# A change to a kernel

A Trainium2 kernel in raw Bass for eight cores. Each change is traced through the code before it is run; then its result is given, and at the end why.

## The inputs

From the reference program:

~~~python
D_MODEL = 1024
BATCH = 8
SEQ = 2048
DEPTH = 1
DEC_BATCH = 16
DEC_SEQ = 2048
MIX_WIDTH = D_MODEL
RET_WIDTH = MIX_WIDTH // 2
SSM_WIDTH = MIX_WIDTH - RET_WIDTH
RET_HEADS = 4
RET_HEAD_DIM = RET_WIDTH // RET_HEADS
RET_CHUNK = 128
ROPE_BASE = 10000.0
SSM_GROUP = 16
SSM_GROUPS = SSM_WIDTH // SSM_GROUP
SSM_STATE = 64
DT_MIN = 1e-3
DT_MAX = 1e-1
D_FF = 2816
CONV_WIDTH = 3
EPS = 1e-6
IN_WIDTH = 4 * RET_WIDTH + SSM_WIDTH
def setup_inputs(seed: int = 0) -> dict:
    key = jax.random.key(seed)
    ks = jax.random.split(key, 24)
    f32 = jnp.float32
    nrm = lambda k, s, sc: jax.random.normal(k, s, f32) * sc
    n_idx = jnp.arange(SSM_STATE, dtype=f32)
    sdir = (DEPTH, 2, SSM_GROUPS)
    return {
        "x_prompt": jax.random.normal(ks[0], (BATCH, SEQ, D_MODEL), f32),
        "x_sample": jax.random.normal(ks[1], (DEC_BATCH, DEC_SEQ, D_MODEL), f32),
        "norm_mix": 1.0 + nrm(ks[2], (DEPTH, D_MODEL), 0.02),
        "w_in": nrm(ks[3], (DEPTH, D_MODEL, IN_WIDTH), D_MODEL ** -0.5),
        "ret_gn_gain": 1.0 + nrm(ks[4], (DEPTH, RET_WIDTH), 0.02),
        "s5_lambda_re": -0.5 + nrm(ks[5], sdir + (SSM_STATE,), 0.01),
        "s5_lambda_im": math.pi * n_idx + nrm(ks[6], sdir + (SSM_STATE,), 0.01),
        "s5_log_dt": jax.random.uniform(ks[7], sdir, f32, math.log(DT_MIN), math.log(DT_MAX)),
        "s5_B_re": nrm(ks[8], sdir + (SSM_STATE, SSM_GROUP), (2 * SSM_GROUP) ** -0.5),
        "s5_B_im": nrm(ks[9], sdir + (SSM_STATE, SSM_GROUP), (2 * SSM_GROUP) ** -0.5),
        "s5_C_re": nrm(ks[10], sdir + (SSM_GROUP, SSM_STATE), SSM_STATE ** -0.5),
        "s5_C_im": nrm(ks[11], sdir + (SSM_GROUP, SSM_STATE), SSM_STATE ** -0.5),
        "s5_D": nrm(ks[12], (DEPTH, SSM_WIDTH), 1.0),
        "s5_glu_w": nrm(ks[13], (DEPTH, SSM_WIDTH, SSM_WIDTH), SSM_WIDTH ** -0.5),
        "s5_glu_b": nrm(ks[14], (DEPTH, SSM_WIDTH), 0.01),
        "w_out": nrm(ks[15], (DEPTH, MIX_WIDTH, D_MODEL), MIX_WIDTH ** -0.5),
        "norm_ffn": 1.0 + nrm(ks[16], (DEPTH, D_MODEL), 0.02),
        "w_up": nrm(ks[17], (DEPTH, D_MODEL, 2 * D_FF), D_MODEL ** -0.5),
        "conv_w": nrm(ks[18], (DEPTH, CONV_WIDTH, 2 * D_FF), CONV_WIDTH ** -0.5),
        "conv_b": nrm(ks[19], (DEPTH, 2 * D_FF), 0.01),
        "w_down": nrm(ks[20], (DEPTH, D_FF, D_MODEL), D_FF ** -0.5),
        "norm_final": 1.0 + nrm(ks[21], (D_MODEL,), 0.02),
    }
~~~

## The kernel

This version passes the check below. Parts that the changes do not touch are left out, as marked.

~~~python
import math
import contextlib
import numpy as np
import concourse.bass as bass
import concourse.mybir as mybir
from concourse.alu_op_type import AluOpType as ALU
from concourse.bass_utils import run_bass_kernel_spmd
F32 = mybir.dt.float32
BF16 = mybir.dt.bfloat16
AF = mybir.ActivationFunctionType
EPS = 1e-6
L = 2048
DM = 1024
NSEQ = 3
NCORES = 8
DFF = 2816
NCT = 22
LN_G = [math.log(1.0 - 2.0 ** (-5.0 - h)) for h in range(4)]
G256 = [math.exp(256.0 * lg) for lg in LN_G]
LNSC = math.log(128.0 ** -0.5)
TWO_PI = 2.0 * math.pi
MAGIC = 12582912.0
SIN_SCALE = 6.283185
WIN_COLS = 3584
WIN = 410
WINDOWS = [(a, min(a + WIN, L)) for a in range(0, L, WIN)]
GROUPS = [(0, 1), (2, 3), (4,)]
TILES = [range(0, 6), range(6, 12), range(12, 16)]
RING = 1024
NPAIR = NCT // 2
NWU = 3
SCAN = [("in", j) for j in range(1, 8)] + [("across", j) for j in range(1, 16)] + [("carry", j) for j in range(7)]
SCAN_AT = {0: [2] * 4 + [1] * 16,
# ... lines 34 to 37 left out
FS_AT = {(3, 14): 0, (3, 15): 1, (3, 17): 2, (3, 18): 3, (4, 2): 4, (4, 3): 5, (4, 4): 6, (4, 5): 7}
class Sig:
    def __init__(self, nc, st, name, counts, step=1):
        self.sem = st.enter_context(nc.semaphore(name))
        self.name = name
        self.step = step
        self.n = 0
        self.old = counts.get(name)
        self.now = {}
        counts[name] = self.now
    def __call__(self, *key):
        self.n += self.step
        self.now[key] = self.n
        return self.sem, self.step
    def __getitem__(self, key):
        if not isinstance(key, tuple):
            key = (key,)
        if self.old is None:
            return self.sem, 1
        return self.sem, self.old[key]
class Mem:
    def __init__(self, big, cap):
        self.big = big
        self.cap = cap
        self.top = 0
        self.hw = 0
    def alloc(self, nbytes, dt=BF16, pattern=None, **kw):
        nbytes = (nbytes + 63) // 64 * 64
        off = self.top
        self.top += nbytes
        self.hw = max(self.hw, self.top)
        assert self.top <= self.cap, ("SBUF overflow", self.top, self.cap)
        ap = self.big[:, off // 2:(off + nbytes) // 2]
        if dt is F32:
            ap = ap.bitcast(F32)
        if pattern is not None:
            ap = ap.rearrange(pattern, **kw)
        return ap
def emit(nc, counts):
    def din(name, shape, dt=F32):
        return nc.dram_tensor(name, list(shape), dt, kind="ExternalInput").ap()
    x_d = din("x", [NSEQ, L, DM])
    y_d = nc.dram_tensor("y", [NSEQ, L, DM], F32, kind="ExternalOutput").ap()
# ... lines 81 to 100 left out
    wI = nc.dram_tensor("wI_s", [128, 8 * WIN_COLS], BF16).ap()
    wG = nc.dram_tensor("wG_s", [512, 512], BF16).ap()
    wO = nc.dram_tensor("wO_s", [DM, DM], BF16).ap()
    wU = nc.dram_tensor("wU_s", [128, NPAIR * 4096], BF16).ap()
    wD = nc.dram_tensor("wD_s", [DFF, DM], BF16).ap()
    x1_d = nc.dram_tensor("x1_s", [NSEQ, L, DM], F32).ap()
    s5taps = nc.dram_tensor("s5taps_s", [16, 32 * 496], BF16).ap()
    s5sum = nc.dram_tensor("s5sum_s", [128, 16384], BF16).ap()
    s5far = nc.dram_tensor("s5far_s", [128, 16384], BF16).ap()
    CAP = 207 * 1024
    with contextlib.ExitStack() as st:
        big = st.enter_context(nc.sbuf_tensor("big", [128, CAP // 2], BF16))
        ph = [st.enter_context(nc.psum_tensor("ph%d" % i, [128, 1024], F32)) for i in range(4)]
        M = Mem(big, CAP)
        def sig(name, step=1):
            return Sig(nc, st, name, counts, step)
        def pbf(i):
            return ph[i // 2][:, i % 2 * 512:(i % 2 + 1) * 512]
        def pbb(i):
            return pbf(i).bitcast(BF16)
        H0, H1 = slice(0, 64), slice(64, 128)
        ident = M.alloc(256)
        identc = M.alloc(256)
        identn = M.alloc(256)
        onesm = M.alloc(256)
        COS = M.alloc(4096)
        SINS = M.alloc(4096)
        Dm = M.alloc(4 * 384 * 4, F32, "p (h n) -> p h n", h=4)
        XI = M.alloc(4096, F32, "p (h n) -> p h n", h=4)
        ZFB = M.alloc(64, F32)
        cst = M.alloc(128, F32)
        gain = M.alloc(64, F32)
        glub = M.alloc(64, F32)
        cw = M.alloc(44 * 3 * 4, F32)[:, 0:132].rearrange("p (c k) -> p c k", k=3)
        cb = M.alloc(44 * 4, F32)
        MPr = M.alloc(9 * 128, F32, "p (q g) -> p q g", q=9)
        MPB = M.alloc(9 * 256, F32, "p (q r g) -> p q r g", q=9, r=2)
        stat = M.alloc(6 * 16 * 4, F32, "p (a i) -> p a i", a=6)
        MBASE = M.top
        def at(kb, nbytes, dt=BF16, pattern=None, **kw):
            M.top = MBASE + int(kb * 1024)
            return M.alloc(nbytes, dt, pattern, **kw)
        CE, CLSC, CMH = 0, 1, 2
        cvals = {CE: EPS, CLSC: LNSC, CMH: -0.5}
        for h in range(4):
            cvals[4 + h] = LN_G[h]
            cvals[8 + h] = 255.0 * LN_G[h] + LNSC
            cvals[12 + h] = 127.0 * LN_G[h] + LNSC
            cvals[16 + h] = 128.0 * LN_G[h] + LNSC
        M.top = MBASE
        identf = M.alloc(512, F32)
        pidx = M.alloc(64, F32)
        hi = M.alloc(64, F32)
        imod = M.alloc(64, F32)
        invf = M.alloc(64, F32)
        sgn = M.alloc(64, F32)
        nd = M.alloc(384 * 4, F32)
        nidx = M.alloc(1024, F32)
        sm = {}
# ... lines 160 to 166 left out
        EB = [M.alloc(2048, F32, "p (g t) -> p g t", g=32) for _ in range(2)]
        EC = [M.alloc(2048, F32, "p (g t) -> p g t", g=32) for _ in range(2)]
# ... lines 169 to 183 left out
        FB = [M.alloc(8192, BF16, "p (r m) -> p r m", r=2) for _ in range(2)]
        FC = [M.alloc(16384, F32, "p (r m) -> p r m", r=2) for _ in range(2)]
# ... lines 186 to 189 left out
        V = at(32, 16384, BF16, "p (i c) -> p i c", i=16)
# ... lines 191 to 193 left out
        UJ = at(48, 16384, BF16, "p (k g m) -> p k g m", k=2, g=32)
# ... lines 195 to 197 left out
        NX = 4
        AHEAD = 2
# ... lines 200 to 206 left out
        M.top = MBASE + 120 * 1024
        wq = [M.alloc(4096, BF16, "p (k n) -> p k n", k=8) for _ in range(2)]
        wg = M.alloc(2048, BF16, "p (k n) -> p k n", k=8)
        qT = M.alloc(4096)
        kT = M.alloc(4096)
        qf = M.alloc(4096)
        qb = M.alloc(4096)
# ... lines 214 to 219 left out
        Sm = M.alloc(8192, BF16, "p (c a n) -> p c a n", c=8, a=2)
# ... lines 221 to 225 left out
        WX = at(48, 32 * 384 * 2, BF16, "p (g m) -> p g m", g=32)
        YJ = at(128.5, 16384, BF16, "p (t c) -> p t c", t=16)
# ... lines 228 to 241 left out
        M.top = MBASE + 160 * 1024 + 512
        acc = [[M.alloc(WIN * 4, F32) for vg in range(2)] for sl in range(2)]
        glb = [M.alloc(WIN * 4, F32) for _ in range(2)]
        M.top = MBASE + 170 * 1024 + 512
        yo = [M.alloc(4096, F32) for _ in range(2)]
        junk3 = M.alloc(2048)
        c_cst, c_pool, c_et = sig("c_cst"), sig("c_pool"), sig("c_et")
        c_dve, c_act = sig("c_dve"), sig("c_act")
# ... lines 250 to 256 left out
        g_eps = sig("g_eps")
        a_ss, g_rs, v_hb, p_tr, a_hT, v_hT = sig("a_ss"), sig("g_rs"), sig("v_hb"), sig("p_tr"), sig("a_hT"), sig("v_hT")
        l_wv, p_v, a_V, v_V = sig("l_wv", 16), sig("p_v"), sig("a_V"), sig("v_V")
        l_wu, p_u, a_UJ, v_UJ = sig("l_wu", 16), sig("p_u"), sig("a_UJ"), sig("v_UJ")
        p_tru, a_Ub, v_Ub = sig("p_tru"), sig("a_Ub"), sig("v_Ub")
        l_ws, p_sum, a_Sx, v_Sx = [sig("l_ws%d" % i, 16) for i in range(2)], sig("p_sum"), sig("a_Sx"), sig("v_Sx")
        l_wq, l_wg = [sig("l_wq0", 16), sig("l_wq1", 16)], sig("l_wg", 16)
        p_grp, a_gs, v_r, g_rot, g_qf, g_qb = sig("p_grp"), sig("a_gs"), sig("v_r"), sig("g_rot"), sig("g_qf"), sig("g_qb")
        p_trk, a_K, p_kv, v_R, a_Rbf = sig("p_trk"), sig("a_K"), sig("p_kv"), sig("v_R"), sig("a_Rbf")
        p_sc, v_Sm, p_o, a_sq, p_mean = sig("p_sc"), sig("v_Sm"), sig("p_o"), sig("a_sq"), sig("p_mean")
        a_oln, a_ors, v_on, g_mixr, v_scan = sig("a_oln"), sig("a_ors"), sig("v_on"), sig("g_mixr"), sig("v_scan")
        g_fz, a_Fs, l_wx, l_wf = sig("g_fz"), sig("a_Fs"), sig("l_wx", 16), [sig("l_wf%d" % i, 16) for i in range(2)]
        p_y, a_YJ, v_YJ, p_try, a_yg = sig("p_y"), sig("a_YJ"), sig("v_YJ"), sig("p_try"), sig("a_yg")
        l_gluw, p_glu, a_gt, g_mixs, v_mixs = sig("l_gluw", 16), sig("p_glu"), sig("a_gt"), sig("g_mixs"), sig("v_mixs")
        l_wo, l_nf, l_xr = sig("l_wo", 16), sig("l_nf", 16), [sig("l_xr%d" % i, 16) for i in range(2)]
        p_op, v_x1, a_ss2, g_rs2, v_hb2 = sig("p_op"), sig("v_x1"), sig("a_ss2"), sig("g_rs2"), sig("v_hb2")
        p_tr2, a_h2T, st_x1 = sig("p_tr2"), sig("a_h2T"), [sig("st_x1%d" % i, 16) for i in range(3)]
        l_wup, l_wdn, l_nfb = [sig("l_wup%d" % i, 16) for i in range(NWU)], sig("l_wdn", 16), sig("l_nfb", 16)
        p_z, a_z, v_c1, v_c2 = sig("p_z"), sig("a_z"), sig("v_c1"), sig("v_c2")
        a_gl, g_aT, p_dn, v_x2, l_x1 = sig("a_gl"), sig("g_aT"), sig("p_dn"), sig("v_x2"), [sig("l_x1%d" % i, 16) for i in range(3)]
        a_ss3, g_rs3, v_yo, st_y = sig("a_ss3"), sig("g_rs3"), sig("v_yo"), [sig("st_y%d" % i, 16) for i in range(2)]
        UNIT_V, UNIT_U = 20480, 24576
        def unit_q(which, h):
            return (which * 4 + h) * 2048
        def unit_g(h):
            return 16384 + h * 1024
        def wI_unit(off, ncols):
            return wI[:, off:off + 8 * ncols].rearrange("p (k c) -> p k c", k=8)
        def w_in_cols(c0, ncols):
            return w_in_d.rearrange("(k p) c -> p k c", p=128)[:, :, c0:c0 + ncols]
        def done_by(a, v, n):
            return a if n % 2 == 0 else v
# ... lines 289 to 318 left out
        def sp_norm_ahead(sync, s):
            if s > 0:
                sync.wait_ge(*p_z[s - 1, GROUPS[-1][-1], NCT - 1, 1])
            for i in range(NX):
                sync.dma_start(out=xt[i], in_=x_d[s, i * 128:(i + 1) * 128, :]).then_inc(*l_xt[i](s, i))
                if i == 0:
                    sync.dma_start(out=nmixb, in_=nmix_d.partition_broadcast(128)).then_inc(*l_nm(s))
            if s > 0:
                sync.wait_ge(*g_aT[s - 1, GROUPS[-1][-1], NCT - 1])
            else:
                sync.wait_ge(*cv_v[0])
            sync.dma_start(out=wv, in_=wI_unit(UNIT_V, 512)).then_inc(*l_wv(s))
# ... lines 331 to 358 left out
        def sp_heads(sync, s):
            for h in range(1, 4):
                load_head(sync, s, h, "g")
                load_head(sync, s, h, "k")
                load_head(sync, s, h, "q")
# ... lines 364 to 392 left out
        def load_wup(sync, s, gi, cp):
            n = gi * NPAIR + cp
            if n >= NWU:
                pg, pc = divmod(n - NWU, NPAIR)
                sync.wait_ge(*p_z[s, GROUPS[pg][-1], pc * 2 + 1, 1])
            elif s == 0 and n == 0:
                sync.wait_ge(*cv_up[NPAIR - 1, 1])
            sync.dma_start(out=wup[n % NWU].rearrange("p k v n -> p (k v n)"), in_=wU[:, cp * 4096:(cp + 1) * 4096]).then_inc(*l_wup[n % NWU](s, n))
# ... lines 401 to 403 left out
            def load_x1(i):
                if i >= 3:
                    sync.wait_ge(*v_yo[s, i - 3])
                else:
                    sync.wait_ge(*st_x1[15 % 3][s, 15])
                    sync.wait_ge(*st_x1[14 % 3][s, 14])
                    sync.wait_ge(*st_x1[13 % 3][s, 13])
                sync.dma_start(out=x1[i % 3], in_=x1_d[s, i * 128:(i + 1) * 128, :]).then_inc(*l_x1[i % 3](s, i))
            def store_y(gi):
                for i in TILES[gi]:
                    sync.wait_ge(*v_yo[s, i])
                    sync.dma_start(out=y_d[s, i * 128:(i + 1) * 128, :], in_=yo[i % 2]).then_inc(*st_y[i % 2](s, i))
                    if i + 3 < 16:
                        load_x1(i + 3)
# ... lines 418 to 434 left out
        def pool_program(gpsimd):
# ... lines 436 to 442 left out
            gpsimd.iota(out=pidx[:, 0:1], pattern=[[0, 1]], base=0, channel_multiplier=1, allow_small_or_imprecise_dtypes=True).then_inc(*c_pool("pidx"))
            gpsimd.iota(out=lidx, pattern=[[1, 2048]], base=0, channel_multiplier=0, allow_small_or_imprecise_dtypes=True).then_inc(*c_pool("lidx"))
            gpsimd.iota(out=nd, pattern=[[1, 384]], base=-128, channel_multiplier=-1, allow_small_or_imprecise_dtypes=True).then_inc(*c_pool("nd"))
            gpsimd.iota(out=nidx, pattern=[[1, 256]], base=0, channel_multiplier=0, allow_small_or_imprecise_dtypes=True).then_inc(*c_pool("nidx"))
            gpsimd.dma_start(out=wI_unit(UNIT_V, 512), in_=w_in_cols(2560, 512)).then_inc(*cv_v(0))
            gpsimd.dma_start(out=wI_unit(UNIT_U, 512), in_=w_in_cols(3072, 512)).then_inc(*cv_u(0))
# ... lines 449 to 478 left out
        def rstd(gpsimd, squares, done, a, i):
            gpsimd.wait_ge(*squares)
            gpsimd.tensor_single_scalar(out=stat[:, a, i:i + 1], in_=stat[:, a, i:i + 1], scalar=EPS, op=ALU.add).then_inc(*g_eps(a, g_eps.n))
            gpsimd.wait_ge(g_eps.sem, g_eps.n)
            gpsimd.tensor_tensor(out=stat[:, a + 1, i:i + 1], in0=stat[:, a, i:i + 1], in1=cst[:, CMH:CMH + 1], op=ALU.pow).then_inc(*done)
        def convert_wup(gpsimd, cp, vg):
            dst = wU[:, cp * 4096:(cp + 1) * 4096].rearrange("p (k v n) -> p k v n", k=8, v=2)[:, :, vg, :]
            src = w_up_d.rearrange("(k p) n -> p k n", p=128)[:, :, vg * DFF + cp * 256:vg * DFF + (cp + 1) * 256]
            gpsimd.dma_start(out=dst, in_=src).then_inc(*cv_up(cp, vg))
# ... lines 488 to 502 left out
        def pool_rot(gpsimd, s, h, n):
# ... lines 504 to 508 left out
            if h > 0 and which:
                gpsimd.wait_ge(*v_Sm[s, h - 1, ui * 2 + 1])
            if h > 0 and not which:
                gpsimd.wait_ge(*p_o[s, h - 1, ui * 2 + 1])
            gpsimd.tensor_tensor(out=dst[:, tsl], in0=r1[rr], in1=r2[rr], op=ALU.add).then_inc(*g_rot(s, h, which, ui))
            if not which:
                q3 = qT[:, tsl].rearrange("p (j n) -> p j n", j=2)
                gpsimd.wait_ge(*g_rot[s, h, which, ui])
                gpsimd.tensor_tensor(out=qf[:, tsl].rearrange("p (j n) -> p j n", j=2), in0=q3,
                                     in1=XI[:, h, :].unsqueeze(1).to_broadcast([128, 2, 256]), op=ALU.mult).then_inc(*g_qf(s, h, ui))
                gpsimd.tensor_tensor(out=qb[:, tsl].rearrange("p (j n) -> p j n", j=2), in0=q3,
                                     in1=XI[:, h, ::-1].unsqueeze(1).to_broadcast([128, 2, 256]), op=ALU.mult).then_inc(*g_qb(s, h, ui))
        def pool_glu(gpsimd, s):
            gpsimd.wait_ge(*p_grp[s, 3, 19])
# ... lines 523 to 555 left out
        def act_program(scalar):
            act_setup(scalar)
            for s in range(NSEQ):
                act_norm(scalar, s)
                act_u(scalar, s)
                act_heads(scalar, s)
                act_s5out(scalar, s)
                act_outproj(scalar, s)
                act_ffn(scalar, s)
        def act_setup(scalar):
            scalar.wait_ge(*c_dve["imod"])
            scalar.activation(out=invf[:, 0:1], in_=imod[:, 0:1], func=AF.Exp, scale=-math.log(10000.0) / 64.0).then_inc(*c_act("invf"))
            scalar.wait_ge(*l_small["dt"][0])
            scalar.activation(out=sm["dt"], in_=sm["dt"], func=AF.Exp).then_inc(*c_act("dt"))
            scalar.wait_ge(*c_pool["nidx"])
            scalar.wait_ge(*c_cst[19])
            scalar.activation(out=nd, in_=nd, func=AF.Abs).then_inc(*c_act("nd"))
            scalar.wait_ge(*c_act["nd"])
            for h in range(4):
                scalar.activation(out=Dm[:, h, :], in_=nd, func=AF.Exp, scale=LN_G[h], bias=cst[:, CLSC:CLSC + 1]).then_inc(*c_act("Dm", h))
                scalar.activation(out=XI[:, h, :], in_=nidx, func=AF.Exp, scale=LN_G[h], bias=cst[:, 4 + h:5 + h]).then_inc(*c_act("XI", h))
                for a in range(2):
                    fb, bb = (8 + h, CLSC) if a == 0 else (12 + h, 16 + h)
                    scalar.activation(out=ZFB[:, h * 4 + a:h * 4 + a + 1], in_=pidx[:, 0:1], func=AF.Exp, scale=-LN_G[h], bias=cst[:, fb:fb + 1]).then_inc(*c_act("ZF", h, a))
                    scalar.activation(out=ZFB[:, h * 4 + 2 + a:h * 4 + 3 + a], in_=pidx[:, 0:1], func=AF.Exp, scale=LN_G[h], bias=cst[:, bb:bb + 1]).then_inc(*c_act("ZB", h, a))
            for k in ("sin", "cos"):
                scalar.wait_ge(*c_dve[k + "_arg"])
                scalar.activation(out=ta if k == "sin" else tb_, in_=ta if k == "sin" else tb_, func=AF.Sin, scale=SIN_SCALE).then_inc(*c_act(k))
            for q in range(4):
                for b in range(4):
                    scalar.wait_ge(*p_sT[q, b])
                    if q >= 2 and b == 0:
                        scalar.wait_ge(*st_sum[q % 2][q - 2])
                    scalar.activation(out=stgB[q % 2][:, b * 1024:(b + 1) * 1024], in_=pbb(b), func=AF.Copy).then_inc(*a_sT(q, b))
            for q in range(4):
                for r in range(2):
                    scalar.wait_ge(*c_dve["C", q, r])
                    if q >= 2 and r == 0:
                        scalar.wait_ge(*st_far[q % 2][q - 2])
                    scalar.activation(out=stgC[q % 2][:, r, :], in_=FC[q % 2][:, r, :], func=AF.Copy).then_inc(*a_far(q, r))
                for gl in range(8):
                    g = q * 8 + gl
                    scalar.wait_ge(*p_tap[g])
                    scalar.activation(out=taps[0:16, g, :], in_=pbf(4 + g % 4)[0:16, 0:496], func=AF.Copy).then_inc(*a_tap(g))
        def act_sq(scalar, s, i):
            scalar.wait_ge(*l_xt[i % NX][s, i])
            if i > 0:
                scalar.wait_ge(*a_ss[s, i - 1])
            elif s > 0:
                scalar.wait_ge(*g_aT[s - 1, GROUPS[-1][-1], NCT - 1])
            scalar.activation(out=junk, in_=xt[i % NX], func=AF.Square, scale=1.0 / 32.0, accum_out=stat[:, 0, i:i + 1]).then_inc(*a_ss(s, i))
        def act_norm(scalar, s):
            for i in range(18):
                if (AHEAD if s > 0 else 0) <= i < 16:
                    act_sq(scalar, s, i)
                if i >= 2 and i % 2 == 0:
                    t = i - 2
                    scalar.wait_ge(*p_tr[s, t])
                    scalar.activation(out=hT[:, :, t * 128:(t + 1) * 128], in_=pbb(t % 2).rearrange("p (k t) -> p k t", k=8), func=AF.Copy).then_inc(*a_hT(s, t))
                if i >= 3 and i % 2 == 1:
                    t = i - 3
                    scalar.wait_ge(*p_v[s, t])
                    scalar.activation(out=V[:, t, :], in_=pbf(2 + t % 2), func=AF.Copy).then_inc(*a_V(s, t))
        def act_u(scalar, s):
            for t in range(0, 16, 2):
                scalar.wait_ge(*p_u[s, t])
                scalar.activation(out=UJ[:, t // 8, :, (t % 8) * 16:(t % 8 + 1) * 16], in_=pbf(4 + t % 4).rearrange("p (g c) -> p g c", g=32), func=AF.Copy).then_inc(*a_UJ(s, t))
                if t >= 10:
                    act_ub(scalar, s, t - 10)
# ... lines 625 to 628 left out
            for b in range(16):
                scalar.wait_ge(*p_sum[s, b])
                scalar.activation(out=Sxj[H0, :, b * 2:b * 2 + 2, :].rearrange("p r g j -> p g r j"), in_=pbf(4 + b % 4)[H0, :].rearrange("p (g r j) -> p g r j", g=2, r=2), func=AF.Copy).then_inc(*a_Sx(s, b))
        def act_ub(scalar, s, m):
            kh, g8 = divmod(m, 4)
            scalar.wait_ge(*p_tru[s, m, 0])
            scalar.activation(out=Ub[:, kh, g8 * 8:g8 * 8 + 4, :].rearrange("p g j -> p (g j)"), in_=pbf(m % 2 * 2), func=AF.Copy).then_inc(*a_Ub(s, m))
        def act_heads(scalar, s):
            for hh in range(5):
                for n in range(20):
                    if hh < 4 and n < 4:
                        scalar.wait_ge(*p_grp[s, hh, n])
                        scalar.activation(out=mixT[:, hh, n * 512:(n + 1) * 512], in_=pbf((hh * 20 + n) % 4), func=AF.Silu).then_inc(*a_gs(s, hh, n))
                    if hh > 0:
                        act_ret(scalar, s, hh - 1, n)
                    if (hh, n) in FS_AT:
                        act_fs(scalar, s, FS_AT[hh, n])
        def act_ret(scalar, s, h, n):
            if n < 2:
                scalar.wait_ge(*p_trk[s, h, n])
                src = pbb(6 + n).rearrange("p (j a d) -> p j a d", j=4, a=2)
                for d, K in enumerate((Kf, Kb)):
                    for a in range(2):
                        scalar.activation(out=K[:, n * 8 + a:(n + 1) * 8:2, :], in_=src[:, :, a, :], func=AF.Copy,
                                          scale=ZFB[:, h * 4 + d * 2 + a:h * 4 + d * 2 + a + 1]).then_inc(*a_K(s, h, n, d, a))
            if 2 <= n < 9:
                r = n - 2
                scalar.wait_ge(*v_R[s, h, r])
                scalar.activation(out=Rbf[:, r, :, :].rearrange("p a e -> p (a e)"), in_=R32, func=AF.Copy).then_inc(*a_Rbf(s, h, r))
            if n in (11, 13, 15, 17):
                b4 = (n - 11) // 2
                scalar.wait_ge(*p_o[s, h, b4 * 2 + 1])
                if b4 >= 2:
                    scalar.wait_ge(*p_mean[s, h, b4 - 2])
                scalar.activation(out=sq[b4 % 2], in_=pbf(6 + b4 % 2), func=AF.Square).then_inc(*a_sq(s, h, b4))
            if n in (13, 15, 17, 19):
                b4 = (n - 13) // 2
                scalar.wait_ge(*p_mean[s, h, b4])
                if b4 > 0:
                    scalar.wait_ge(*v_on[s, h, b4 - 1])
                scalar.activation(out=sd, in_=pbf(4), func=AF.Ln, bias=cst[:, CE:CE + 1]).then_inc(*a_oln(s, h, b4))
                scalar.wait_ge(*a_oln[s, h, b4])
                scalar.activation(out=sd, in_=sd, func=AF.Exp, scale=-0.5).then_inc(*a_ors(s, h, b4))
        def act_fs(scalar, s, m):
            if m == 0:
                scalar.wait_ge(*v_scan[s, len(SCAN) - 1, 3])
            if m == 4:
                scalar.wait_ge(*p_grp[s, 3, 19])
            rows = slice(m // 2 * 16, m // 2 * 16 + 16)
            if m % 2 == 0:
                scalar.activation(out=Fs[H0, rows, 16:128], in_=Sxm[H0, rows, 0:112], func=AF.Copy).then_inc(*a_Fs(s, m, 0))
                scalar.activation(out=Fs[H0, rows, 1:16], in_=Sxm[H0, rows, 112:127], func=AF.Copy).then_inc(*a_Fs(s, m))
            else:
                scalar.activation(out=Fs[H1, rows, 0:112], in_=Sxm[H1, rows, 111::-1], func=AF.Copy).then_inc(*a_Fs(s, m, 0))
                scalar.activation(out=Fs[H1, rows, 112:127], in_=Sxm[H1, rows, 126:111:-1], func=AF.Copy).then_inc(*a_Fs(s, m))
        def act_s5out(scalar, s):
            for ct in range(5):
                for m in range(4):
                    if ct < 4 and m % 2 == 0:
                        n = ct * 4 + m
                        scalar.wait_ge(*p_y[s, n])
                        scalar.activation(out=YJ[:, :, n * 32:(n + 1) * 32].rearrange("p t (g c) -> p g t c", g=2),
                                          in_=pbf(n % 4).rearrange("p (g t c) -> p g t c", g=2, t=16), func=AF.Copy).then_inc(*a_YJ(s, n))
                    if ct > 0 and m >= 2:
                        th = m - 2
# ... lines 694 to 696 left out
            for n in range(16):
                ct = n % 4
                scalar.wait_ge(*p_glu[s, n])
                if n >= 4:
                    scalar.wait_ge(*(g_mixs if n % 2 else v_mixs)[s, n - 4])
                scalar.activation(out=gt[n % 4], in_=pbf(n % 4), func=AF.Sigmoid, bias=glub[:, ct:ct + 1]).then_inc(*a_gt(s, n))
        def act_outproj(scalar, s):
            for i in range(18):
                if i < 16:
                    scalar.wait_ge(*v_x1[s, i, 1])
                    if i > 0:
                        scalar.wait_ge(*a_ss2[s, i - 1])
                    scalar.activation(out=junk2, in_=x1[i % 3], func=AF.Square, scale=1.0 / 32.0, accum_out=stat[:, 2, i:i + 1]).then_inc(*a_ss2(s, i))
                if i >= 2:
                    t = i - 2
                    scalar.wait_ge(*p_tr2[s, t])
                    scalar.activation(out=h2T[:, :, t * 128:(t + 1) * 128], in_=pbb(4 + t % 2).rearrange("p (k t) -> p k t", k=8), func=AF.Copy).then_inc(*a_h2T(s, t))
        def act_ffn(scalar, s):
            if s == 0:
                scalar.wait_ge(*l_small["cw"][0])
                scalar.wait_ge(*l_small["cb"][0])
            def gelu(gi, k):
                grp = GROUPS[gi]
                c, w = k // len(grp), grp[k % len(grp)]
                a, b = WINDOWS[w]
                scalar.wait_ge(*v_c2[s, w, c, 1])
                if gi > 0 or k >= 2:
                    pg, pk = (gi, k - 2) if k >= 2 else (gi - 1, NCT * len(GROUPS[gi - 1]) - 2 + k)
                    scalar.wait_ge(*g_aT[s, GROUPS[pg][pk % len(GROUPS[pg])], pk // len(GROUPS[pg])])
                scalar.activation(out=glb[k % 2][:, 0:b - a], in_=acc[k % 2][1][:, 0:b - a], func=AF.Gelu_apprx_tanh).then_inc(*a_gl(s, w, c))
            def squares(gi):
                for i in TILES[gi]:
                    scalar.wait_ge(*v_x2[s, i])
                    if i > 0:
                        scalar.wait_ge(*a_ss3[s, i - 1])
                    scalar.activation(out=junk3, in_=x1[i % 3], func=AF.Square, scale=1.0 / 32.0, accum_out=stat[:, 4, i:i + 1]).then_inc(*a_ss3(s, i))
            for gi, grp in enumerate(GROUPS):
                for k, (c, w) in enumerate((c, w) for c in range(NCT) for w in grp):
                    a, b = WINDOWS[w]
                    off = 1 if a > 0 else 0
                    for vg in range(2):
# ... lines 738 to 742 left out
                        scalar.activation(out=acc[k % 2][vg][:, 0:b - a], in_=pbf((k % 2) * 2 + vg)[:, off:off + b - a], func=AF.Identity,
                                          scale=cw[:, ch, 1:2], bias=cb[:, ch:ch + 1]).then_inc(*a_z(s, w, c, vg))
                    if k > 0:
                        gelu(gi, k - 1)
# ... lines 747 to 753 left out
        def dve_program(vector):
            dve_rope_tables(vector)
            dve_s5_tables(vector)
            dve_s5_weights(vector)
            for s in range(NSEQ):
                dve_norm(vector, s)
                dve_u(vector, s)
                dve_heads(vector, s)
                dve_s5out(vector, s)
                dve_outproj(vector, s)
                dve_ffn(vector, s)
        def chained(vector, inst, *key):
            key = key or (c_dve.n,)
            inst.then_inc(*c_dve(*key))
            vector.wait_ge(c_dve.sem, c_dve.n)
        def dve_rope_tables(vector):
# ... lines 770 to 776 left out
            chained(vector, ops.tensor_scalar(out=sgn[:, 0:1], in0=hi[:, 0:1], scalar1=2.0, scalar2=-1.0, op0=ALU.mult, op1=ALU.add))
            vector.wait_ge(*c_act["invf"])
            chained(vector, ops.tensor_scalar(out=ta, in0=lidx, scalar1=invf[:, 0:1], scalar2=1.0 / TWO_PI, op0=ALU.mult, op1=ALU.mult))
            chained(vector, ops.tensor_single_scalar(out=tb_, in_=ta, scalar=0.25, op=ALU.add))
# ... lines 781 to 786 left out
        def dve_rope_last(vector):
            ops = vector
            vector.wait_ge(*c_act["sin"])
            chained(vector, ops.tensor_scalar(out=SINS, in0=ta, scalar1=sgn[:, 0:1], scalar2=None, op0=ALU.mult))
            vector.wait_ge(*c_act["cos"])
            chained(vector, ops.tensor_copy(out=COS, in_=tb_), "rope")
        def dve_s5_tables(vector):
            ops = vector
            def tt(out, in0, in1, op, *key):
                chained(vector, ops.tensor_tensor(out=out, in0=in0, in1=in1, op=op), *key)
            def ts(out, in_, scalar, op):
                chained(vector, ops.tensor_single_scalar(out=out, in_=in_, scalar=scalar, op=op))
            def stt(out, in0, scalar, in1, op0, op1):
                chained(vector, ops.scalar_tensor_tensor(out=out, in0=in0, scalar=scalar, in1=in1, op0=op0, op1=op1))
            lr, li, dt, t0, t1, t2 = (sm[n] for n in ("lr", "li", "dt", "t0", "t1", "t2"))
            AR, AI = sm["AR"], sm["AI"]
# ... lines 803 to 833 left out
            def cmul(orr, oii, ar, ai, br, bi):
                k = ar.shape[1]
                bb, ib = br.unsqueeze(1).to_broadcast([128, k, 32]), bi.unsqueeze(1).to_broadcast([128, k, 32])
                tt(cA[:, 0:k, :], ar, bb, ALU.mult)
                tt(cB[:, 0:k, :], ai, ib, ALU.mult)
                tt(orr, cA[:, 0:k, :], cB[:, 0:k, :], ALU.subtract)
                tt(cA[:, 0:k, :], ar, ib, ALU.mult)
                tt(cB[:, 0:k, :], ai, bb, ALU.mult)
                tt(oii, cA[:, 0:k, :], cB[:, 0:k, :], ALU.add)
# ... lines 843 to 847 left out
            AR, AI = PWr[:, 1, :], PWi[:, 1, :]
# ... lines 849 to 869 left out
            def tt(out, in0, in1, op, *key):
                chained(vector, ops.tensor_tensor(out=out, in0=in0, in1=in1, op=op), *key)
            def bc_g(ap):
                return ap[:, 0:32].unsqueeze(2).to_broadcast([128, 32, 16])
            def v4(ap):
                return ap.rearrange("p (g t c) -> p g t c", g=8, t=16)
            def bX(ap, q):
                return ap[:, q * 8:(q + 1) * 8, :].unsqueeze(2).to_broadcast([128, 8, 16, 16])
            def bE(ap, q):
                return ap[:, q * 8:(q + 1) * 8, :].unsqueeze(3).to_broadcast([128, 8, 16, 16])
# ... lines 880 to 920 left out
        def dve_hb(vector, s, i):
            if i == 0:
                vector.wait_ge(*l_nm[s])
            vector.wait_ge(*g_rs[s, i])
            if i >= 2:
                vector.wait_ge(*p_tr[s, i - 2])
            vector.scalar_tensor_tensor(out=hbs[i % 2], in0=xt[i % NX], scalar=stat[:, 1, i:i + 1], in1=nmixb, op0=ALU.mult, op1=ALU.mult).then_inc(*v_hb(s, i))
        def dve_norm(vector, s):
            for i in range(18):
                if (AHEAD if s > 0 else 0) <= i < 16:
                    dve_hb(vector, s, i)
                if 0 <= i - 1 < 16 and (i - 1) % 2 == 1:
                    vector.wait_ge(*p_tr[s, i - 1])
                    vector.tensor_copy(out=hT[:, :, (i - 1) * 128:i * 128], in_=pbb((i - 1) % 2).rearrange("p (k t) -> p k t", k=8)).then_inc(*v_hT(s, i - 1))
                if 0 <= i - 2 < 16 and (i - 2) % 2 == 1:
                    vector.wait_ge(*p_v[s, i - 2])
                    vector.tensor_copy(out=V[:, i - 2, :], in_=pbf(2 + (i - 2) % 2)).then_inc(*v_V(s, i - 2))
# ... lines 938 to 950 left out
        def dve_ub(vector, s, m):
            kh, g8 = divmod(m, 4)
            vector.wait_ge(*p_tru[s, m, 1])
            vector.tensor_copy(out=Ub[:, kh, g8 * 8 + 4:g8 * 8 + 8, :].rearrange("p g j -> p (g j)"), in_=pbf(m % 2 * 2 + 1)).then_inc(*v_Ub(s, m))
# ... lines 955 to 969 left out
        def dve_rot(vector, s, h, n):
            tb, part = divmod((n - 4) % 8, 2)
            ui = (n - 4) // 2
            dst, table = (r1, COS) if part == 0 else (r2, SINS)
            vector.wait_ge(*p_grp[s, h, n])
            if part == 0 and ui >= 2:
                vector.wait_ge(*g_rot[s, h, 1 - (ui - 2) // 4, (ui - 2) % 4])
            if part == 0 and ui < 2 and h > 0:
                vector.wait_ge(*g_rot[s, h - 1, 0, 2 + ui])
            vector.tensor_tensor(out=dst[ui % 2], in0=pbf((h * 20 + n) % 4), in1=table[:, tb * 512:(tb + 1) * 512], op=ALU.mult).then_inc(*v_r(s, h, n))
        def dve_ret(vector, s, h, n):
# ... lines 981 to 986 left out
                    vector.tensor_copy(out=R32, in_=pbf(4)[:, 0:256]).then_inc(*v_R(s, h, r))
                else:
                    vector.wait_ge(*a_Rbf[s, h, r - 1])
                    vector.scalar_tensor_tensor(out=R32, in0=R32, scalar=G256[h], in1=pbf(4)[:, 0:256], op0=ALU.mult, op1=ALU.add).then_inc(*v_R(s, h, r))
            if 2 <= n < 10:
                c = n - 2
                vector.wait_ge(*p_sc[s, h, c])
                if h > 0:
                    vector.wait_ge(*p_o[s, h - 1, c])
                for a in range(2):
                    inst = vector.tensor_tensor(out=Sm[:, c, a, :], in0=pbf(5)[:, a * 256:(a + 1) * 256], in1=Dm[:, h, 128 - 128 * a:384 - 128 * a], op=ALU.mult)
                inst.then_inc(*v_Sm(s, h, c))
            if n in (13, 15, 17, 19):
                b4 = (n - 13) // 2
                vector.wait_ge(*a_ors[s, h, b4])
                if b4 >= 2:
                    vector.wait_ge(*g_mixr[s, h, b4 - 2])
                elif h > 0:
                    vector.wait_ge(*g_mixr[s, h - 1, b4 + 2])
                vector.scalar_tensor_tensor(out=on[b4 % 2], in0=pbf(6 + b4 % 2), scalar=gain[:, h:h + 1], in1=sd, op0=ALU.mult, op1=ALU.mult).then_inc(*v_on(s, h, b4))
        def dve_scan(vector, s, m, o):
# ... lines 1008 to 1033 left out
        def dve_s5out(vector, s):
            for n in range(1, 16, 2):
                vector.wait_ge(*p_y[s, n])
                vector.tensor_copy(out=YJ[:, :, n * 32:(n + 1) * 32].rearrange("p t (g c) -> p g t c", g=2),
                                   in_=pbf(n % 4).rearrange("p (g t c) -> p g t c", g=2, t=16)).then_inc(*v_YJ(s, n))
            for n in range(0, 16, 2):
                tb, ct = divmod(n, 4)
                tsl = slice(tb * 512, (tb + 1) * 512)
                vector.wait_ge(*a_gt[s, n])
                vector.tensor_tensor(out=mixT[:, 4 + ct, tsl], in0=gt[n % 4], in1=yg[:, ct, tsl], op=ALU.mult).then_inc(*v_mixs(s, n))
# ... lines 1044 to 1062 left out
        def dve_ffn(vector, s):
# ... lines 1064 to 1079 left out
            for gi, grp in enumerate(GROUPS):
                for k, (c, w) in enumerate((c, w) for c in range(NCT) for w in grp):
# ... lines 1082 to 1086 left out
                    for vg in range(2):
                        A_ = acc[k % 2][vg]
# ... lines 1089 to 1091 left out
                    for vg in range(2):
                        A_ = acc[k % 2][vg]
# ... lines 1094 to 1102 left out
        def pe_program(tensor):
            pe_setup(tensor)
            for s in range(NSEQ):
                pe_norm(tensor, s)
                pe_u(tensor, s)
                pe_heads(tensor, s)
                pe_s5out(tensor, s)
                pe_outproj(tensor, s)
                pe_ffn(tensor, s)
# ... lines 1112 to 1207 left out
        def pe_heads(tensor, s):
            tensor.wait_ge(*a_V[s, 14])
            tensor.wait_ge(*v_V[s, 15])
            for hh in range(5):
                for n in range(20):
                    if hh < 4:
                        pe_group(tensor, s, hh, n)
                    if hh > 0:
                        pe_ret(tensor, s, hh - 1, n)
# ... lines 1217 to 1234 left out
        def pe_ret(tensor, s, h, n):
# ... lines 1236 to 1247 left out
            if 2 <= n < 9:
                r = n - 2
                if r == 0:
                    tensor.wait_ge(*a_K[s, h, 1, 1, 1])
                    if h > 0:
                        tensor.wait_ge(*a_oln[s, h - 1, 3])
                else:
                    tensor.wait_ge(*v_R[s, h, r - 1])
                for d, (K, c) in enumerate(((Kf, r), (Kb, 7 - r))):
                    for a in range(2):
                        inst = tensor.matmul(pbf(4)[:, d * 128:(d + 1) * 128], lhsT=K[:, c * 2 + a, :], rhs=V[:, c * 2 + a, hs], start=a == 0, stop=a == 1)
                inst.then_inc(*p_kv(s, h, r))
            if 2 <= n < 10:
                c = n - 2
                if c > 0:
                    tensor.wait_ge(*v_Sm[s, h, c - 1])
                elif h > 0:
                    tensor.wait_ge(*v_Sm[s, h - 1, 7])
                tensor.wait_ge(*g_rot[s, h, 0, c // 2])
                for a in range(2):
                    inst = tensor.matmul(pbf(5)[:, a * 256:(a + 1) * 256], lhsT=kT[:, (c * 2 + a) * 128:(c * 2 + a + 1) * 128], rhs=qT[:, c * 256:(c + 1) * 256], start=True, stop=True)
                inst.then_inc(*p_sc(s, h, c))
            if 10 <= n < 18:
                c = n - 10
                b4 = c // 2
                out = pbf(6 + b4 % 2)[:, (c % 2) * 256:(c % 2 + 1) * 256]
                csl = slice(c * 256, (c + 1) * 256)
                if c % 2 == 0 and b4 >= 2:
                    tensor.wait_ge(*v_on[s, h, b4 - 2])
                tensor.wait_ge(*v_Sm[s, h, c])
                tensor.wait_ge(*g_qb[s, h, c // 2])
                for a in range(2):
                    tensor.matmul(out, lhsT=V[:, c * 2 + a, hs], rhs=Sm[:, c, a, :], start=a == 0, stop=False)
                if c > 0:
                    tensor.wait_ge(*a_Rbf[s, h, c - 1])
                    inst = tensor.matmul(out, lhsT=Rbf[:, c - 1, 0, :], rhs=qf[:, csl], start=False, stop=c == 7)
                if c < 7:
                    tensor.wait_ge(*a_Rbf[s, h, 6 - c])
                    inst = tensor.matmul(out, lhsT=Rbf[:, 6 - c, 1, :], rhs=qb[:, csl], start=False, stop=True)
                inst.then_inc(*p_o(s, h, c))
            if n in (13, 15, 17, 19):
                b4 = (n - 13) // 2
                tensor.wait_ge(*a_sq[s, h, b4])
                if b4 > 0:
                    tensor.wait_ge(*a_oln[s, h, b4 - 1])
                else:
                    tensor.wait_ge(*v_R[s, h, 6])
                tensor.matmul(pbf(4), lhsT=onesm, rhs=sq[b4 % 2], start=True, stop=True).then_inc(*p_mean(s, h, b4))
        def pe_s5out(tensor, s):
            tensor.wait_ge(*v_r[s, 3, 19])
# ... lines 1298 to 1302 left out
            for ct in range(5):
# ... lines 1304 to 1317 left out
                if ct > 0:
                    tensor.wait_ge(*a_YJ[s, ct * 4 - 2])
                    tensor.wait_ge(*v_YJ[s, ct * 4 - 1])
                    for th in range(2):
                        if ct > 1:
                            tensor.wait_ge(*a_yg[s, ct - 2, th])
                        elif th == 0:
                            tensor.wait_ge(*a_oln[s, 3, 3])
                            tensor.wait_ge(*v_Sm[s, 3, 7])
                        else:
                            tensor.wait_ge(*v_on[s, 3, 3])
                        for t in range(8):
                            inst = tensor.matmul(pbf(4 + th * 2 + t // 4)[:, t % 4 * 128:(t % 4 + 1) * 128], lhsT=YJ[:, th * 8 + t, (ct - 1) * 128:ct * 128], rhs=identn, start=True, stop=True)
                        inst.then_inc(*p_try(s, ct - 1, th))
            tensor.wait_ge(*a_yg[s, 3, 1])
            tensor.wait_ge(*l_gluw[s])
            for n in range(16):
                tb, ct = divmod(n, 4)
                if n >= 4:
# ... lines 1337 to 1403 left out
def build_program():
    counts = {}
    emit(bass.Bass("TRN2", target_bir_lowering=False), counts)
    nc = bass.Bass("TRN2", target_bir_lowering=False)
    emit(nc, dict(counts))
    return nc
def _prep_weights(inp):
# ... lines 1411 to 1413 left out
    def swap(w):
        w4 = w.reshape(DM, 4, 2, 64)
        return np.ascontiguousarray(w4[:, :, ::-1, :]).reshape(DM, 512)
    def inter(w):
        a = w.reshape(DM, 4, 1, 128)
        b = swap(w).reshape(DM, 4, 1, 128)
        return np.concatenate([a, b], axis=2).reshape(DM, 1024)
    w_in_a = np.ascontiguousarray(np.concatenate([inter(q), inter(k), g, v, u], axis=1))
    def col(vec, n):
        return np.ascontiguousarray(np.asarray(vec, f).reshape(n, 128).T)
# ... lines 1424 to 1426 left out
    def st2(a):
        return np.ascontiguousarray(a.transpose(0, 2, 1).reshape(128, 32))
# ... lines 1429 to 1433 left out
    def b2(B):
        return np.ascontiguousarray(B.transpose(0, 2, 1, 3).reshape(128, 512))
    def c2(C):
        return np.ascontiguousarray(C.transpose(0, 3, 1, 2).reshape(128, 512))
    dsk = np.asarray(inp["s5_D"], f)[0]
    drep = np.ascontiguousarray(np.tile(dsk.reshape(32, 16).T, (8, 1)))
# ... lines 1440 to 1459 left out
_CACHE = {}
# ... lines 1461 to 1477 left out
~~~

## The check

Each version is built for the chip and then run in the instruction-level simulator with its race detector on. The run must end, and the outputs must be finite and agree with the reference within bounds. A version can fail by a data race, a semaphore race, a deadlock, NaN or inf, wrong values, a read of memory that it has not written, or a refusal by the build. The simulator fills memory that was never written with NaN and refuses most reads of bytes that still belong to an earlier tile.

## Change 1, to the kernel above

~~~diff
--- before.py
+++ after.py
@@ -107,7 +107,7 @@
     s5taps = nc.dram_tensor("s5taps_s", [16, 32 * 496], BF16).ap()
     s5sum = nc.dram_tensor("s5sum_s", [128, 16384], BF16).ap()
     s5far = nc.dram_tensor("s5far_s", [128, 16384], BF16).ap()
-    CAP = 207 * 1024
+    CAP = 207 * 1024 + 512
     with contextlib.ExitStack() as st:
         big = st.enter_context(nc.sbuf_tensor("big", [128, CAP // 2], BF16))
         ph = [st.enter_context(nc.psum_tensor("ph%d" % i, [128, 1024], F32)) for i in range(4)]
@@ -128,6 +128,7 @@
         Dm = M.alloc(4 * 384 * 4, F32, "p (h n) -> p h n", h=4)
         XI = M.alloc(4096, F32, "p (h n) -> p h n", h=4)
         ZFB = M.alloc(64, F32)
+        ZOD = M.alloc(64, F32)
         cst = M.alloc(128, F32)
         gain = M.alloc(64, F32)
         glub = M.alloc(64, F32)
@@ -147,6 +148,8 @@
             cvals[8 + h] = 255.0 * LN_G[h] + LNSC
             cvals[12 + h] = 127.0 * LN_G[h] + LNSC
             cvals[16 + h] = 128.0 * LN_G[h] + LNSC
+            cvals[20 + h] = -LN_G[h] + LNSC
+            cvals[24 + h] = -128.0 * LN_G[h] + LNSC
         M.top = MBASE
         identf = M.alloc(512, F32)
         pidx = M.alloc(64, F32)
@@ -263,7 +266,7 @@
         l_wq, l_wg = [sig("l_wq0", 16), sig("l_wq1", 16)], sig("l_wg", 16)
         p_grp, a_gs, v_r, g_rot, g_qf, g_qb = sig("p_grp"), sig("a_gs"), sig("v_r"), sig("g_rot"), sig("g_qf"), sig("g_qb")
         p_trk, a_K, p_kv, v_R, a_Rbf = sig("p_trk"), sig("a_K"), sig("p_kv"), sig("v_R"), sig("a_Rbf")
-        p_sc, v_Sm, p_o, a_sq, p_mean = sig("p_sc"), sig("v_Sm"), sig("p_o"), sig("a_sq"), sig("p_mean")
+        p_sc, v_Sm, a_So, p_o, a_sq, p_mean = sig("p_sc"), sig("v_Sm"), sig("a_So"), sig("p_o"), sig("a_sq"), sig("p_mean")
         a_oln, a_ors, v_on, g_mixr, v_scan = sig("a_oln"), sig("a_ors"), sig("v_on"), sig("g_mixr"), sig("v_scan")
         g_fz, a_Fs, l_wx, l_wf = sig("g_fz"), sig("a_Fs"), sig("l_wx", 16), [sig("l_wf%d" % i, 16) for i in range(2)]
         p_y, a_YJ, v_YJ, p_try, a_yg = sig("p_y"), sig("a_YJ"), sig("v_YJ"), sig("p_try"), sig("a_yg")
@@ -568,7 +571,7 @@
             scalar.wait_ge(*l_small["dt"][0])
             scalar.activation(out=sm["dt"], in_=sm["dt"], func=AF.Exp).then_inc(*c_act("dt"))
             scalar.wait_ge(*c_pool["nidx"])
-            scalar.wait_ge(*c_cst[19])
+            scalar.wait_ge(*c_cst[27])
             scalar.activation(out=nd, in_=nd, func=AF.Abs).then_inc(*c_act("nd"))
             scalar.wait_ge(*c_act["nd"])
             for h in range(4):
@@ -578,6 +581,7 @@
                     fb, bb = (8 + h, CLSC) if a == 0 else (12 + h, 16 + h)
                     scalar.activation(out=ZFB[:, h * 4 + a:h * 4 + a + 1], in_=pidx[:, 0:1], func=AF.Exp, scale=-LN_G[h], bias=cst[:, fb:fb + 1]).then_inc(*c_act("ZF", h, a))
                     scalar.activation(out=ZFB[:, h * 4 + 2 + a:h * 4 + 3 + a], in_=pidx[:, 0:1], func=AF.Exp, scale=LN_G[h], bias=cst[:, bb:bb + 1]).then_inc(*c_act("ZB", h, a))
+                    scalar.activation(out=ZOD[:, h * 2 + a:h * 2 + a + 1], in_=pidx[:, 0:1], func=AF.Exp, scale=LN_G[h] * (2 * a - 1), bias=cst[:, 20 + 4 * a + h:21 + 4 * a + h]).then_inc(*c_act("ZO", h, a))
             for k in ("sin", "cos"):
                 scalar.wait_ge(*c_dve[k + "_arg"])
                 scalar.activation(out=ta if k == "sin" else tb_, in_=ta if k == "sin" else tb_, func=AF.Sin, scale=SIN_SCALE).then_inc(*c_act(k))
@@ -655,6 +659,15 @@
                 r = n - 2
                 scalar.wait_ge(*v_R[s, h, r])
                 scalar.activation(out=Rbf[:, r, :, :].rearrange("p a e -> p (a e)"), in_=R32, func=AF.Copy).then_inc(*a_Rbf(s, h, r))
+            if 2 <= n < 10:
+                c = n - 2
+                scalar.wait_ge(*p_sc[s, h, c])
+                if h > 0:
+                    scalar.wait_ge(*p_o[s, h - 1, c])
+                for a in range(2):
+                    inst = scalar.activation(out=Sm[:, c, a, (1 - a) * 128:(2 - a) * 128], in_=pbf(5)[:, 128 + 128 * a:256 + 128 * a], func=AF.Copy,
+                                             scale=ZOD[:, h * 2 + a:h * 2 + a + 1])
+                inst.then_inc(*a_So(s, h, c))
             if n in (11, 13, 15, 17):
                 b4 = (n - 11) // 2
                 scalar.wait_ge(*p_o[s, h, b4 * 2 + 1])
@@ -993,9 +1006,8 @@
                 vector.wait_ge(*p_sc[s, h, c])
                 if h > 0:
                     vector.wait_ge(*p_o[s, h - 1, c])
-                for a in range(2):
-                    inst = vector.tensor_tensor(out=Sm[:, c, a, :], in0=pbf(5)[:, a * 256:(a + 1) * 256], in1=Dm[:, h, 128 - 128 * a:384 - 128 * a], op=ALU.mult)
-                inst.then_inc(*v_Sm(s, h, c))
+                vector.tensor_tensor(out=Sm[:, c, :, :].rearrange("p a (b n) -> p (a b) n", b=2)[:, ::3, :], in0=pbf(5).rearrange("p (x n) -> p x n", x=4)[:, ::3, :],
+                                     in1=Dm[:, h, 128:256].unsqueeze(1).to_broadcast([128, 2, 128]), op=ALU.mult).then_inc(*v_Sm(s, h, c))
             if n in (13, 15, 17, 19):
                 b4 = (n - 13) // 2
                 vector.wait_ge(*a_ors[s, h, b4])
@@ -1261,11 +1273,16 @@
                 c = n - 2
                 if c > 0:
                     tensor.wait_ge(*v_Sm[s, h, c - 1])
+                    tensor.wait_ge(*a_So[s, h, c - 1])
                 elif h > 0:
                     tensor.wait_ge(*v_Sm[s, h - 1, 7])
+                    tensor.wait_ge(*a_So[s, h - 1, 7])
                 tensor.wait_ge(*g_rot[s, h, 0, c // 2])
+                tensor.wait_ge(*g_qb[s, h, c // 2])
                 for a in range(2):
-                    inst = tensor.matmul(pbf(5)[:, a * 256:(a + 1) * 256], lhsT=kT[:, (c * 2 + a) * 128:(c * 2 + a + 1) * 128], rhs=qT[:, c * 256:(c + 1) * 256], start=True, stop=True)
+                    for b, query in enumerate(((qT, qf), (qb, qT))[a]):
+                        inst = tensor.matmul(pbf(5)[:, a * 256 + b * 128:a * 256 + (b + 1) * 128], lhsT=kT[:, (c * 2 + a) * 128:(c * 2 + a + 1) * 128],
+                                             rhs=query[:, c * 256 + b * 128:c * 256 + (b + 1) * 128], start=True, stop=True)
                 inst.then_inc(*p_sc(s, h, c))
             if 10 <= n < 18:
                 c = n - 10
@@ -1275,6 +1292,7 @@
                 if c % 2 == 0 and b4 >= 2:
                     tensor.wait_ge(*v_on[s, h, b4 - 2])
                 tensor.wait_ge(*v_Sm[s, h, c])
+                tensor.wait_ge(*a_So[s, h, c])
                 tensor.wait_ge(*g_qb[s, h, c // 2])
                 for a in range(2):
                     tensor.matmul(out, lhsT=V[:, c * 2 + a, hs], rhs=Sm[:, c, a, :], start=a == 0, stop=False)
@@ -1324,6 +1342,7 @@
                         elif th == 0:
                             tensor.wait_ge(*a_oln[s, 3, 3])
                             tensor.wait_ge(*v_Sm[s, 3, 7])
+                            tensor.wait_ge(*a_So[s, 3, 7])
                         else:
                             tensor.wait_ge(*v_on[s, 3, 3])
                         for t in range(8):
~~~

### Trace

1. The hunks in order:
- `CAP` grows by 512 bytes.
- `ZOD`, 64 bytes of F32, is placed after `ZFB`, so `MBASE` moves by 64.
- `cvals` gains columns 20..27.
- A semaphore `a_So` is made.
- ACT setup waits `c_cst[27]` and writes eight `ZOD` columns.
- `act_ret` writes the off-diagonal blocks of `Sm` from `pbf(5)`.
- `dve_ret` writes only the diagonal blocks, in one instruction.
- `pe_ret` makes four 128-column score matmuls from `qT`, `qf` and `qb`, with waits on `a_So` and `g_qb`.
- The output matmuls and `pe_s5out` also wait `a_So`.

2. Space. `MBASE` in bytes: four 256s give 1024, `COS`/`SINS` 8192 (9216), `Dm` 6144 (15360), `XI` 4096 (19456), `ZFB` 64, `ZOD` 64, `cst` 128, `gain` 64, `glub` 64 (19840), `cw` 576, `cb` 192, `MPr` 1152, `MPB` 2304, `stat` 384. The total is 24448, against 24384 before. Every later address moves by 64. The old top was at most 211968, so the new one is at most 212032, below the new cap of 212480. The Trainium skill's SBUF page gives 224 KiB less 16 KiB of scratch, 212992 bytes. It fits.

3. Constants. `cst` holds 32 floats, so column 27 exists. In the `cvals` loop the last key inserted is 24+3 = 27. The old wait on key 19 with only 19 entries (column 3 is absent) shows that keys are columns rather than positions. The memset lines are left out; if they follow `cvals`, 27 is the last. `ZOD` uses columns h*2+a, 0..7 of 16. ACT writes them during setup, before the sin/cos activations that DVE waits for. ACT reads them only in `act_ret`, much later and behind waits that follow that chain.

4. Are the factors right? `nd` is |x-128-p|, so `Dm` for a=0 is g^|n-p|·sc, and for a=1 it is g^|n-128-p|·sc. For a=0, n=128..255, `qf` carries `XI` = g^(n+1). `ZOD` for a=0 is exp(-lg·p - lg + LNSC), and the product is g^(n-p)·sc. For a=1, n=0..127, `qb` carries g^(256-n). `ZOD` is exp(lg·p - 128lg + LNSC), and the product is g^(128+p-n)·sc. The bias column 20+4a+h is 20+h or 24+h, as needed. The largest factor, h=0, is about exp(128·0.0317) = 58. Values agree.

5. Placement. PE writes a*256+b*128: `qT` at 0, `qf` at 128, `qb` at 256, `qT` at 384. ACT reads 128:256 for a=0 into `Sm[:, c, 0, 128:256]`, and 256:384 for a=1 into `Sm[:, c, 1, 0:128]`. DVE takes blocks `::3` of four, which are 0 and 3, shape [128,2,128], with `Dm[:, h, 128:256]` = g^|m-p|·sc broadcast twice. Both diagonals need exactly that. All four blocks of `Sm` are written before `p_o`. Only one DVE tensor input is in PSUM, and the bf16 outputs go to SBUF, so the operands are legal.

6. PE accumulation. Four matmuls with `start=True, stop=True` write disjoint columns of one bank. Each start clears written-bits over the bank but keeps data, and no group stays open for a second matmul. This loses nothing.

7. Is `qf` complete when PE reads it after only `g_qb[s, h, c // 2]`? Pool issues `qf` and then `qb` for the same ui. The GPSIMD page says an instruction completes only when all eight cores finish, and TensorE's page calls each Q7 strict FIFO. Each core has finished its share of `qf` before its share of `qb`. Ordered.
Overwrite: the next head's q rotation waits `p_o[s, h - 1, ui * 2 + 1]`, which follows the score matmuls. For `kT`, `v_Sm[s, h - 1, ui * 2 + 1]` lies behind `p_sc`, hence behind every read of those keys.

8. Could the waits form a cycle? Trip n=2, c=0: PE makes kv r=0, then waits `g_qb[s,h,0]`, produced during the previous hh. ACT waits `v_R[0]`, writes `Rbf`, then waits `p_sc[0]`. DVE's Sm work waits `p_sc[0]` and never `a_So`.
Middle trip n=5, c=3: kv r=3 needs `v_R[2]`, and scores need `v_Sm[2]` and `a_So[2]`, both from slot 4.
Last trip n=9, c=7: no `Rbf`; scores need `a_So[6]`. The next head's c=0 needs `a_So[h-1,7]`. Per head the semaphore rises by 8, to 96 after three sequences.
Pool's qb for ui=3 follows its own rotation and needs `p_o[h-1,7]` from n=17 of the earlier ret. All edges point to earlier slots among the printed lines; parts of `dve_ret`, `pool_heads` and `pe_ret` are left out.

9. Reuse of bank 5 and `Sm`. PE waits both `v_Sm` and `a_So` before overwriting `pbf(5)`, and `pe_s5out` waits both at c=7 before its th=0 transposes. ACT waits `p_o[s, h-1, c]` before rewriting `Sm`, and output matmuls wait both writers. For h=0, `p_sc` follows the previous sequence's `p_o` in PE order, with PE completing matmuls in order. These reuse edges close.

10. Do ACT and DVE collide in bank 5? ACT runs `scalar.wait_ge(*p_sc[s, h, c])` and then reads `pbf(5)[:, 128 + 128 * a:256 + 128 * a]`. DVE runs `vector.wait_ge(*p_sc[s, h, c])` and then reads `pbf(5).rearrange("p (x n) -> p x n", x=4)[:, ::3, :]`. `pbf(5)` is the upper half of `ph[2]`, 512 floats, one 2 KiB bank. Both engines read all 128 partitions, so all four quadrants coincide.
The columns are disjoint, 0..127 and 384..511 against 128..383, and both are reads. The Trainium skill's PSUM page nevertheless states that any two of the engines on one bank and quadrant at once collide, read with read included and disjoint columns included, with wrong data and an error.

11. Does something order those two reads? At c=0, h=0, DVE reaches the wait after `v_R[0]`. ACT reaches it after `Rbf`, itself after `v_R[0]`. `Rbf` may delay ACT, but nothing makes ACT wait for DVE's score read. DVE has no wait on `a_So`, and ACT none on `v_Sm` of the same c. At c=7 ACT has no `Rbf` step at all, so the increment of `p_sc` releases both directly.
The split elsewhere differs. `act_ub` and `dve_ub` take banks m%2*2 and m%2*2+1. `YJ` is split by the parity of n, thus by bank. The printed Sx read by ACT takes only `H0`. The mean/`on` pair runs through `a_ors`. No printed place has both engines free to read the same bank on the same partitions.

12. Weighing. Values, space, first writes, buffer reuse and wait order close on the printed lines. The unordered ACT and DVE reads of bank 5, repeated for every c, head and sequence, remain. A checker comparing only bytes would let two disjoint reads through, which leaves some chance of a pass. Under the stated bank rule the forecast is a PSUM bank conflict, first possible in the first head's score blocks.

Verdict before the run: it fails with a data race (chance of passing: 42 in 100).

### Result

The version failed with a data race.

~~~text
PsumBankConflict: PSUM bank conflict (core 0): Activation READ(ph2) and the earlier DVE READ(ph2) both use PSUM bank 5, partitions 0-31, and nothing orders them: the earlier instruction is DVE instruction #296 and engine Activation is only synchronized with DVE instructions through #295.
Prior Instruction I-8545 : DVE TensorTensor out=[dt.bfloat16@big_set+97472:[[106240, 128], [384, 2], [1, 128]]] in=[dt.float32@ph2_set+512:[[1024, 128], [384, 2], [1, 128]], dt.float32@big_set+2432:[[53120, 128], [0, 2], [1, 128]]] op=AluOpType.mult  update:S[v_Sm]++1
Current Instruction I-3274 : ACT Activation out=[dt.bfloat16@big_set+97600:[[106240, 128], [1, 128]]] in=[dt.float32@ph2_set+640:[[1024, 128], [1, 128]], 0, dt.float32@big_set+4880:[[53120, 128], [1, 1]], 0] func=ActivationFunctionType.Copy 
~~~

## Trying a fix

Steps 10 and 11 found this fault. DVE instruction #296 (I-8545) reads `ph2` from column 512, and Activation I-3274 reads from 640, the `a=0` block, both in bank 5. Activation is synchronized only through #295, so it needs `v_Sm` of the same `c`.

~~~diff
--- before.py
+++ after.py
@@ -663,4 +663,5 @@
                 c = n - 2
                 scalar.wait_ge(*p_sc[s, h, c])
+                scalar.wait_ge(*v_Sm[s, h, c])
                 if h > 0:
                     scalar.wait_ge(*p_o[s, h - 1, c])
~~~

`v_Sm[s, h, c]` now puts both ACT reads behind the DVE read. The next DVE read waits for `p_sc`, which PE raises only after `a_So` of the previous block, so the reverse direction is also ordered. DVE needs no `a_So` of the same `c` to produce this `v_Sm`, so no printed cycle appears. No count or space changes. Left-out waits in the DVE head loop and a second fault hidden by this one remain the risk. Chance of passing: 88 in 100.

The patched version passed the check.

The pass confirms that a `v_Sm` wait ahead of ACT's two copies orders the bank 5 reads, and that the left-out waits form no deadlock with it in the simulator; the patched version was not run on a chip. It cures the fault and keeps the split of work. What it gives up is the overlap of ACT's score reads with DVE's read of the same block.

## Why change 1 failed

The rule that decides the case stands on the Trainium skill's PSUM page and goes by bank and quadrant, for reads as for writes, whatever the columns. In the kernel before change 1, DVE alone read the scores.

A chip would be exposed too: that page reports measured read-read collisions with disjoint columns, an error status and wrong data. This kernel's timing there is not run.

The trace in hindsight. The forecast was right, and steps 10 and 11 decided it. Step 4's 58 is the decay part alone: with `LNSC` in the exponent, as that step writes it, the largest `ZOD` value is about 5.1, and its conclusion stands. Step 8's closing words, that all edges point to earlier slots, are too strong: its own `v_R` and `p_sc` edges lie within one slot, though they form no cycle. The space sum recounts to 24448 against 24384, and 211968 + 64 = 212032 stays under 212480. The result settles step 12's doubt whether disjoint reads would be let through: they are refused. Step 3 rested on the left-out memsets of `cst`, and step 8 on left-out parts of `dve_ret`, `pool_heads` and `pe_ret`. The patched version keeps those constants and all of the change's waits, and adds one wait, so its pass supports both steps.

To carry over. When work on one PSUM tile is split between ScalarE and VectorE, check that their parts lie in different banks or quadrants, or that a wait orders them; disjoint columns and read-only access do not help.
